# A change to a kernel

A Trainium2 kernel in raw Bass. Each change is traced through the code before it is run; then its result is given, and at the end why.

## The inputs

From the reference program:

~~~python
D_MODEL = 1024
BATCH = 1
SEQ = 1024
DEPTH = 1
DEC_BATCH = 8
DEC_SEQ = 4
PAST_LEN = 2048
PAGE_SIZE = 128
A_HEADS = 4
A_DK = 128
A_DV = 128
A_WIDTH = A_HEADS * A_DK
A_CHUNK = 64
ATT_GROUPS = ((128, 1), (512, 4), (2048, 16))
N_GROUPS = 3
G_HEADS = 4
HEAD_DIM = 128
ATT_WIDTH = N_GROUPS * G_HEADS * HEAD_DIM
ATT_BLOCK = 128
ROT_DIM = HEAD_DIM // 4
ROPE_THETA = 500000.0
SPLITS = (A_WIDTH, 2 * A_WIDTH, 3 * A_WIDTH, 4 * A_WIDTH,
          4 * A_WIDTH + ATT_WIDTH, 4 * A_WIDTH + 2 * ATT_WIDTH, 4 * A_WIDTH + 3 * ATT_WIDTH)
IN_COLS = 4 * A_WIDTH + 3 * ATT_WIDTH + 2 * D_MODEL
P_HEADS = 8
N_KEYS = 128
N_EXPERTS = N_KEYS * N_KEYS
P_QDIM = 256
P_HALF = P_QDIM // 2
P_TOPK = 16
P_BLOCK = 256
EPS = 1e-6
kernel_name = "hgrn2_dilated_window_peer_adaln_step"
_drawn_inputs = setup_inputs
def setup_inputs(seed: int = 0) -> dict:
    key = jax.random.key(seed)
    ks = iter(jax.random.split(key, 32))
    nrm = lambda shape, scale: jax.random.normal(next(ks), shape, jnp.float32) * scale
    gain = lambda shape: 1.0 + nrm(shape, 0.02)
    D = D_MODEL
    return {
        "x_prompt": nrm((BATCH, SEQ, D), 1.0),
        "x_sample": nrm((DEC_BATCH, DEC_SEQ, D), 1.0),
        "cache_kv_g1": nrm((DEPTH, DEC_BATCH, 2, G_HEADS, min(ATT_GROUPS[0][0], PAST_LEN), HEAD_DIM), 1.0),
        "cache_kv_g2": nrm((DEPTH, DEC_BATCH, 2, G_HEADS, min(ATT_GROUPS[1][0], PAST_LEN), HEAD_DIM), 1.0),
        "cache_kv_g3": nrm((DEPTH, DEC_BATCH, 2, G_HEADS, min(ATT_GROUPS[2][0], PAST_LEN), HEAD_DIM), 1.0),
        "state_hgrn": nrm((DEPTH, DEC_BATCH, A_HEADS, A_DK, A_DV), 1.0),
        "c_prompt": nrm((BATCH, D), 1.0),
        "c_sample": nrm((DEC_BATCH, D), 1.0),
        "w_ada": nrm((DEPTH, D, 6 * D), 0.5 * D ** -0.5),
        "b_ada": nrm((DEPTH, 6 * D), 0.02),
        "norm1_w": gain((DEPTH, D)),
        "norm2_w": gain((DEPTH, D)),
        "w_in": nrm((DEPTH, D, IN_COLS), D ** -0.5),
        "lb_logits": nrm((DEPTH + 1, A_WIDTH), 0.5),
        "hgrn_norm_w": gain((DEPTH, A_DV)),
        "q_norm_w": gain((DEPTH, HEAD_DIM)),
        "k_norm_w": gain((DEPTH, HEAD_DIM)),
        "w_branch_a": nrm((DEPTH, A_WIDTH, D), A_WIDTH ** -0.5),
        "w_branch_b": nrm((DEPTH, G_HEADS * HEAD_DIM, D), (G_HEADS * HEAD_DIM) ** -0.5),
        "w_out": nrm((DEPTH, D, D), D ** -0.5),
        "peer_wq": nrm((DEPTH, D, P_HEADS * P_QDIM), D ** -0.5),
        "peer_qn_w": gain((DEPTH, P_QDIM)),
        "peer_k1": nrm((DEPTH, P_HEADS, N_KEYS, P_HALF), P_HALF ** -0.5),
        "peer_k2": nrm((DEPTH, P_HEADS, N_KEYS, P_HALF), P_HALF ** -0.5),
        "peer_u": nrm((DEPTH, N_EXPERTS, D), D ** -0.5),
        "peer_v": nrm((DEPTH, N_EXPERTS, D), P_HEADS ** -0.5),
    }
def setup_inputs(seed=0):
    import zlib
    import numpy as np
    out = dict(_drawn_inputs(seed))
    spreads = {}
    factors = {'cache_kv_g1': 5.8,
     'cache_kv_g2': 5.959,
     'cache_kv_g3': 6.173,
     'norm1_w': 3.011,
     'norm2_w': 20.1,
     'hgrn_norm_w': 8.0,
     'q_norm_w': 8.0,
     'k_norm_w': 4.031,
     'peer_qn_w': 22.854}
    for name, (base, spread) in spreads.items():
        noise = np.random.default_rng([zlib.crc32(name.encode()), seed]).standard_normal(out[name].shape)
        drawn = base * np.exp(spread * noise) if base else spread * noise
        out[name] = __import__('jax').numpy.asarray(drawn.astype(out[name].dtype))
    for name, factor in factors.items():
        out[name] = (out[name] * factor).astype(out[name].dtype)
    return out
~~~

## The kernel

This version passes the check below. Parts that the changes do not touch are left out, as marked.

~~~python
import numpy as np
import concourse.bass as bass
from concourse import mybir
from contextlib import ExitStack
F32 = mybir.dt.float32
F32R = mybir.dt.float32r
U32 = mybir.dt.uint32
I32 = mybir.dt.int32
ALU = mybir.AluOpType
ACT = mybir.ActivationFunctionType
AX_X = mybir.AxisListType.X
P = 128
D = 1024
# ... lines 14 to 19 left out
HEADS, DH = 4, 128
WIDTH = HEADS * DH
GROUPS = ((128, 1), (512, 4), (2048, 16))
ROT = DH // 4
HALF_ROT = ROT // 2
THETA = 500000.0
CHUNK = 32
# ... lines 27 to 32 stand in the diff
START = 1
BLOCK = 512
T_Q, T_F, T_G, T_GATE = 0, WIDTH, 2 * WIDTH, 3 * WIDTH
R_I, R_Q, R_K, R_V = 0, WIDTH, 4 * WIDTH, 7 * WIDTH
class Order:
    def __init__(self, eng, sem):
        self.eng, self.sem, self.n = eng, sem, 0
    def link(self, ins):
        self.n += 1
        ins.then_inc(self.sem, 1)
        self.eng.wait_ge(self.sem, self.n)
    def restart(self):
        if self.n:
            self.eng.sem_clear(self.sem)
        self.n = 0
def wait_apart(eng, sem, value, done_sem, done_value):
    if not isinstance(value, int):
        value = eng.to_reg(value)
    eng.wait_ge(done_sem, done_value)
    eng.wait_ge(sem, value)
def consts_phase(nc, sem, const):
    block_ready = sem("const_parts")
    with nc.Block() as block:
        @block.gpsimd
        def _(pool):
            nc.gpsimd.memset(const["zeros"][:], 0.0)
# ... lines 59 to 62 left out
            nc.gpsimd.affine_select(out=const["ident"][:], in_=const["ident"][:], compare_op=ALU.not_equal,
                                    fill=1.0, base=0, pattern=[[-1, P]], channel_multiplier=1)
            nc.gpsimd.iota(const["iota16"][:], pattern=[[1, TOPK]], base=0, channel_multiplier=0,
                           allow_small_or_imprecise_dtypes=True).then_inc(const["ready"], 3)
def mod_phase(nc, ctx, sem, const, x, dram):
    sb = lambda name, shape, dt=F32: ctx.enter_context(nc.sbuf_tensor(name, shape, dt))
    psum = lambda name, shape: ctx.enter_context(nc.psum_tensor(name, shape, F32))
    R = 1 + DEC_B
# ... lines 71 to 78 left out
    acc = psum("mod_acc", [R, 2, BLOCK])
# ... lines 80 to 86 left out
    def _(sp):
# ... lines 88 to 92 left out
        with sp.Fori(1, N_BLOCKS // 2) as i:
            for s in range(2):
                sp.wait_ge(product_done, 2 * i + s - 1)
                sp.dma_start(w[:, s], w_dram[:, :, bass.ds((2 * i + s) * BLOCK, BLOCK)]).then_inc(w_loaded[s], 16)
    @block.scalar
    def _(act):
        act.wait_ge(c_loaded, 48)
        nc.scalar.activation(silu_c[:], c_rows[:], ACT.Silu).then_inc(silu_done, 1)
        with act.Fori(0, N_BLOCKS // 2) as i:
            for s in range(2):
                act.wait_ge(row_ready, 2 * i + s + 1 + START)
                act.dma_start(dram["mod"][:, bass.ds((2 * i + s) * BLOCK, BLOCK)], out[:, s, :]).then_inc(stored[s], 16)
# ... lines 105 to 107 left out
    def _(pe):
# ... lines 109 to 113 left out
        with pe.Fori(0, N_BLOCKS // 2) as i:
            for s in range(2):
                pe.wait_ge(w_loaded[s], 16 * i + 16)
                wait_apart(pe, row_ready, ((2 * i + s) - 1 if s else 2 * i) + START, c_copied, 1)
                for c in range(DC):
                    ins = nc.tensor.matmul(acc[:, s, :], c_t[:, c, :], w[:, s, c, :], start=(c == 0), stop=(c == DC - 1))
                ins.then_inc(product_done, 1)
    @block.vector
    def _(dve):
        dve.wait_ge(c_turned, 1)
        nc.vector.tensor_copy(c_t[:], c_psum[:]).then_inc(c_copied, 1)
        with dve.Fori(0, N_BLOCKS // 2) as i:
            for s in range(2):
                dve.wait_ge(product_done, 2 * i + s + 1)
                dve.wait_ge(stored[s], 16 * i + START)
                nc.vector.tensor_tensor(out[:, s, :], acc[:, s, :], bias[:, bass.ds((2 * i + s) * BLOCK, BLOCK)],
                                        ALU.add).then_inc(row_ready, 1)
def norm_phase(nc, ctx, sem, const, tag, src_rows, norm_w, mod, shift_at, scale_at, n_hi, n_lo, keep_rows):
    sb = lambda name, shape, dt=F32: ctx.enter_context(nc.sbuf_tensor(name + tag, shape, dt))
# ... lines 133 to 149 left out
    def all_tiles(eng, run):
        with eng.Fori(0, N_PAIRS) as i:
# ... lines 152 to 155 left out
    def _(sp):
# ... lines 157 to 159 left out
        for b in range(DEC_B):
            t = slice(b * DEC_T, (b + 1) * DEC_T)
# ... lines 162 to 168 left out
    def _(act):
        own_order = Order(act, own)
        def run(n, i, s, w):
            act.wait_ge(rows_loaded[s], 16 * i + 16)
            own_order.link(nc.scalar.activation(junk[0:w, :], rows[0:w, s, :], ACT.Square, accum_out=stat[0:w, s, 0:1]))
            nc.scalar.activation(stat[0:w, s, 1:2], stat[0:w, s, 0:1], ACT.Sqrt, bias=const["eps"][0:w, :],
                                 scale=1.0 / D).then_inc(root_done, 1)
            if keep_rows is not None:
# ... lines 177 to 180 left out
        if keep_rows is not None:
# ... lines 182 to 184 left out
    def _(dve):
# ... lines 186 to 193 left out
        def run(n, i, s, w):
            gain, shift = (scale_p, shift_p) if w == P else (scale_s, shift_s)
            dve.wait_ge(root_done, n + 1)
            order.link(nc.vector.reciprocal(stat[0:w, s, 2:3], stat[0:w, s, 1:2]))
            if keep_rows is not None:
# ... lines 199 to 203 left out
            part = (slice(None), slice(None), bass.ds(n * P, w))
            order.link(nc.vector.tensor_copy(n_hi[part], turned[:, s, :, 0:w]))
            nc.vector.tensor_tensor(n_lo[part], turned[:, s, :, 0:w], n_hi[part].bitcast(F32), ALU.subtract).then_inc(copied, 1)
# ... lines 207 to 216 left out
def project_phase(nc, ctx, sem, const, n_hi, n_lo, x, consts, dram, new_state_p, new_state_s):
    sb = lambda name, shape, dt=F32: ctx.enter_context(nc.sbuf_tensor(name, shape, dt))
    psum = lambda name, shape: ctx.enter_context(nc.psum_tensor(name, shape, F32))
# ... lines 220 to 253 left out
    update = psum("state_update", [P, 2, WIDTH])
    out = psum("o_out", [P, HEADS, P])
    SLOTS = 3
# ... lines 257 to 262 left out
    acc = psum("h_acc", [P, SLOTS, BLOCK])
# ... lines 264 to 282 left out
    units_of = lambda kind: T_UNITS if kind == "T" else R_UNITS
# ... lines 284 to 286 left out
    assert LOOP_FROM % 2 == 0 and N_P % 2 == 0
# ... lines 288 to 290 left out
    def all_blocks(eng, run):
        before = 0
        for n, (_, kind, to, beside) in enumerate(FIRST):
            run(n, n % 2, n // 2, kind, to, before, before // SLOTS, beside)
            before += len(units_of(kind))
        r = len(R_UNITS)
        with eng.Fori(0, N_PAIRS) as i:
# ... lines 298 to 302 left out
        for n, (_, kind, to, beside) in enumerate(LAST, LOOP_FROM + N_P):
            run(n, n % 2, n // 2, kind, to, before, before // SLOTS, beside)
            before += len(units_of(kind))
        return before
    def all_tiles(eng, run):
        with eng.Fori(0, N_PAIRS) as i:
# ... lines 309 to 313 left out
    s_cols = slice(SEQ, TOK)
# ... lines 315 to 317 left out
    def _(sp):
# ... lines 319 to 328 left out
        with nc.allow_non_contiguous_dma("one bound for each key column"):
# ... lines 330 to 333 left out
        def run(n, s, w_round, kind, to, before, thirds, beside):
            if beside is not None and beside != "sample states":
                if isinstance(beside, tuple):
                    tile, tile_round, slot = beside
                    sp.wait_ge(normed_done, tile + START)
                    load_tile(bass.ds(tile * P, P), P, slot)
# ... lines 340 to 342 left out
            for u, unit in enumerate(units_of(kind)):
                sp.wait_ge(unit_copied, before + (u + 1))
                if kind == "T":
# ... lines 346 to 348 left out
                else:
                    t, k = unit
                    sp.dma_start(dram["h_r"][t * P:t * P + k, bass.ds(to * BLOCK, BLOCK)],
                                 stage[0:k, u % SLOTS, :]).then_inc(h_stored[u % SLOTS], 16)
            if isinstance(n, int) and n == LOOP_FROM - 1:
                for k in range(SLOTS):
                    sp.wait_ge(h_stored[k], 16 * ((before + len(units_of(kind))) // SLOTS))
# ... lines 356 to 359 left out
    def _(pool):
# ... lines 361 to 365 left out
        def split(n, s):
            for k in range(DC // W_PART):
                c = slice(k * W_PART, (k + 1) * W_PART)
                pool.dma_start(w_part[:], w_dram[:, c, bass.ds(n * BLOCK, BLOCK)]).then_inc(w_loaded, 16)
# ... lines 370 to 374 left out
                pool.sem_clear(split_own)
            pool.sem_inc(w_split, 1)
        def run(n, s, w_round, kind, to, before, thirds, beside):
# ... lines 378 to 381 left out
            if isinstance(beside, tuple):
                tile, tile_round, slot = beside
                store(tile, slot, P, bass.ds(tile * P, P))
# ... lines 385 to 397 left out
    def _(act):
# ... lines 399 to 417 left out
        def roots(n, n_cols):
            act.wait_ge(sums_done, n + 1)
            nc.scalar.activation(root[:, :, 0:n_cols], sums[:, :, 0:n_cols], ACT.Sqrt, bias=const["eps"][:, :],
                                 scale=1.0 / DH).then_inc(roots_done, 1)
        def run(n, s, w_round, kind, to, before, thirds, beside):
# ... lines 423 to 432 left out
            for u, unit in enumerate(units_of(kind)):
# ... lines 434 to 437 left out
                nc.scalar.copy(stage[0:p, u % SLOTS, 0:k], acc[0:p, u % SLOTS, 0:k]).then_inc(unit_copied, 1)
# ... lines 439 to 445 left out
        link = order.link
# ... lines 447 to 641 left out
def rotate_phase(nc, ctx, sem, const, x, consts, dram, qk_t):
    sb = lambda name, shape, dt=F32: ctx.enter_context(nc.sbuf_tensor(name, shape, dt))
    NH = 2 * len(GROUPS) * HEADS
    PART = 4
    SLOTS = 3
# ... lines 647 to 651 left out
    weights = sb("qk_weights", [P, 2, DH])
# ... lines 653 to 661 left out
    N_PARTS = NH // PART
# ... lines 663 to 670 left out
    def _(sp):
        sp.dma_start(weights[:, 0, :], x["q_norm_w"].broadcast_to([P, DH])).then_inc(weights_in, 16)
        sp.dma_start(weights[:, 1, :], x["k_norm_w"].broadcast_to([P, DH])).then_inc(weights_in, 16)
        def run(n, i, s, w):
            wait_apart(sp, part_turned, n * N_PARTS + START, weights_in, 32)
            sp.wait_ge(kept[s], i * 16 + START)
            sp.dma_start(raw[0:w, s].rearrange("p a b -> p (a b)"), dram["h_r"][bass.ds(n * P, w), R_Q:R_V]).then_inc(loaded[s], 16)
            sp.dma_start(rot[0:w, s].rearrange("p a b -> p (a b)"), consts["rot"][bass.ds(n * P, w), :]).then_inc(loaded[s], 16)
        all_tiles(sp, run)
    @block.scalar
    def _(act):
        order = Order(act, act_own)
        def measure(n, i, s):
# ... lines 684 to 689 left out
            nc.scalar.activation(roots[:, s, :], sums[:, s, :], ACT.Sqrt, bias=const["eps"][:], scale=1.0 / DH).then_inc(roots_ready, 1)
            order.restart()
        def run(n, i, s, w):
# ... lines 693 to 695 left out
            act.dma_start(dram["qk"][bass.ds(n * P, w), :], raw[0:w, s].rearrange("p a b -> p (a b)")).then_inc(kept[s], 16)
            for part in range(N_PARTS):
                act.wait_ge(part_turned, n * N_PARTS + ((SLOTS - 1) * N_PARTS + part + 1) + START)
                nc.scalar.copy(qk_t[:, part * PART:(part + 1) * PART, bass.ds(n * P, w)],
                               turned[:, part % 2, :, 0:w]).then_inc(part_copied, 1)
# ... lines 701 to 705 left out
    def _(dve):
        order = Order(dve, own)
        link = order.link
        nc.vector.memset(mark[:, 0:1], 0.0).then_inc(part_turned, (SLOTS - 1) * N_PARTS)
        nc.vector.memset(mark[:, 1:2], 0.0).then_inc(rows_ready, 1)
        dve.wait_ge(weights_in, 32)
        def run(n, i, s, w):
# ... lines 713 to 716 left out
            for j in range(2):
                half = raw[0:w, s, j * (NH // 2):(j + 1) * (NH // 2), :]
# ... lines 719 to 732 left out
    def _(pe):
        def run(n, i, s, w):
            pe.wait_ge(rows_ready, n + 2)
            for part in range(N_PARTS):
                if not (isinstance(n, int) and n == 0 and part < 2):
                    pe.wait_ge(part_copied, n * N_PARTS + max(part - 1, 0) + START)
# ... lines 739 to 747 left out
def attention_phase(nc, ctx, sem, const, consts, dram, qk_t, caches, s_t, new_kv_p, new_kv_s):
    sb = lambda name, shape, dt=F32: ctx.enter_context(nc.sbuf_tensor(name, shape, dt))
    psum = lambda name, shape: ctx.enter_context(nc.psum_tensor(name, shape, F32))
    SCALE = float(DH) ** -0.5
# ... lines 752 to 791 left out
    def rows_of(table, g, m, i, s, before):
        if g == 0:
            return [(slice(0, P), table[bass.ds((m - 1) * P if before else m * P, P), :])]
        if g == 1:
            half = table.rearrange("(j i r) c -> j r i c", r=GROUPS[1][1], i=P)[s - 1 if before else s]
# ... lines 797 to 892 left out
        link = order.link
# ... lines 894 to 921 left out
    def _(act):
        def pair(n, p, g, m, i, befores):
            for s in range(2):
                k = 1 + befores[s]
                act.wait_ge(top_ready, n + s + 1)
                for h in range(HEADS):
                    ins = nc.scalar.activation(masked[:, s, h, 0:k, :], masked[:, s, h, 0:k, :], ACT.Exp, bias=top[:, s, 1, h:h + 1],
                                               scale=SCALE, accum_out=result[:, s, h, DH + 1:DH + 2])
# ... lines 930 to 945 left out
    before = np.where(t[None] >= t[:, None], 0.0, MASKED)
# ... lines 947 to 954 left out
def merge_phase(nc, ctx, sem, const, caches, consts, dram, qk_t, s_t):
    sb = lambda name, shape, dt=F32: ctx.enter_context(nc.sbuf_tensor(name, shape, dt))
    psum = lambda name, shape: ctx.enter_context(nc.psum_tensor(name, shape, F32))
    SCALE = float(DH) ** -0.5
    G = len(GROUPS)
# ... lines 960 to 976 left out
    exps_ready, probs_ready, s_turned_done, copied, added = sem("s_exps_ready"), sem("s_probs_ready"), sem("s_p_turned"), sem("s_p_copied"), sem("s_values_added")
# ... lines 978 to 981 left out
    scale = sb("merge_scale", [P, 2, G, HEADS])
# ... lines 983 to 1005 left out
    def _(sp):
        sp.dma_start(mask[:].rearrange("p a b -> p (a b)"), consts["mask_sample"]).then_inc(consts_in, 16)
        sp.dma_start(v_new[:].rearrange("p a b -> p (a b)"), dram["h_r"][SEQ:TOK, R_V:R_V + G * WIDTH]).then_inc(consts_in, 16)
        def run(n, i, s):
            sp.wait_ge(merged_ready, n + START)
            for g in range(G):
                sp.dma_start(parts[:, s, g].rearrange("p h d -> p (h d)"), dram["att"][g][bass.ds(n * P, P), :]).then_inc(in_[s], 16)
# ... lines 1013 to 1021 left out
    def _(dve):
        order = Order(dve, s_own)
        link = order.link
# ... lines 1025 to 1029 left out
        dve.wait_ge(exps_ready, 1)
# ... lines 1031 to 1036 left out
        link = order.link
        nc.vector.memset(mark[:], 0.0).then_inc(merged_ready, 1)
        def run(n, i, s):
# ... lines 1040 to 1043 left out
            nc.vector.tensor_tensor(scale[:, s], tops, top[:, s, :].unsqueeze(1).broadcast_to([P, G, HEADS]), ALU.subtract).then_inc(shifted, 1)
# ... lines 1045 to 1048 left out
            link(nc.vector.tensor_tensor(scale[:, s], scale[:, s], den[:].unsqueeze(1).broadcast_to([P, G, HEADS]), ALU.mult))
            for g in range(G):
                part = parts[:, s, g, :, 0:DH]
                ins = nc.vector.tensor_tensor(part, part, scale[:, s, g, :].unsqueeze(2).broadcast_to([P, HEADS, DH]), ALU.mult)
# ... lines 1053 to 1063 left out
    def _(act):
        act.wait_ge(shift_ready, 1)
        nc.scalar.activation(probs[:], probs[:], ACT.Exp, bias=stat[:, 1:2], scale=SCALE, accum_out=stat[:, 2:3]).then_inc(exps_ready, 1)
        def run(n, i, s):
            act.wait_ge(shifted, n + 1)
            nc.scalar.activation(scale[:, s], scale[:, s], ACT.Exp).then_inc(exps, 1)
            act.wait_ge(out_ready, n + 1)
            act.dma_start(dram["ob_t"][:, bass.ds(n * P, P)].rearrange("(h p) t -> p h t", p=P), out[:, s]).then_inc(stored[s], 16)
# ... lines 1072 to 1078 left out
    def _(pe):
# ... lines 1080 to 1093 left out
        nc.tensor.matmul(summed[:], const["zeros"][:, 0:P], const["zeros"][:, 0:P], start=True, stop=False).then_inc(added, 1)
        pe.wait_ge(copied, 1)
        pe.wait_ge(consts_in, 32)
        for g in range(G):
            for h in range(HEADS):
                r = slice(h * S_TOK, (h + 1) * S_TOK)
# ... lines 1100 to 1122 left out
        nc.tensor.matmul(summed[:], const["zeros"][:, 0:P], const["zeros"][:, 0:P], start=False, stop=True).then_inc(summed_done, 1)
def mix_phase(nc, ctx, sem, const, x, dram, src_rows):
    sb = lambda name, shape, dt=F32: ctx.enter_context(nc.sbuf_tensor(name, shape, dt))
    psum = lambda name, shape: ctx.enter_context(nc.psum_tensor(name, shape, F32))
    NB = SEQ // BLOCK
    w_a, w_b, w_o = sb("w_branch_a", [P, HEADS, D]), sb("w_branch_b", [P, HEADS, D]), sb("w_out", [P, DC, D])
# ... lines 1129 to 1144 left out
    def all_blocks(eng, run):
        with eng.Fori(0, NB) as i:
            run(i, bass.ds(i * BLOCK, BLOCK), BLOCK, i * (BLOCK // P), BLOCK // P)
        run(NB, slice(SEQ, TOK), S_TOK, SEQ // P, 1)
# ... lines 1149 to 1152 left out
    def _(sp):
        for dst, src in ((w_a, "w_branch_a"), (w_b, "w_branch_b")):
# ... lines 1155 to 1166 left out
    def _(act):
        act.dma_start(w_o[:], x["w_out"][0].rearrange("(c p) n -> p c n", p=P)).then_inc(w_out_in, 16)
# ... lines 1169 to 1171 left out
        def run(i, cols, n, before, count):
# ... lines 1173 to 1175 left out
            for t, at, s, w in tiles(before, count, n):
                act.wait_ge(x1_ready, at + 2 + START)
                act.dma_start(dram["x1"][bass.ds(at * P, w), :], rows_out[0:w, s, :]).then_inc(stored[s], 16)
# ... lines 1179 to 1184 left out
        link = order.link
# ... lines 1186 to 1206 left out
    def _(pe):
        pe.wait_ge(w_in_, 32)
        def run(i, cols, n, before, count):
# ... lines 1210 to 1220 left out
            for t, at, s, w in tiles(before, count, n):
                pe.wait_ge(x1_ready, at + START)
                for half in range(D // BLOCK):
                    for c in range(DC):
                        ins = nc.tensor.matmul(out[0:w, s, half * BLOCK:(half + 1) * BLOCK], mix[:, c, t * P:t * P + w],
                                               w_o[:, c, half * BLOCK:(half + 1) * BLOCK], start=(c == 0), stop=(c == DC - 1))
                ins.then_inc(out_done, 1)
        all_blocks(pe, run)
def query_phase(nc, ctx, sem, const, x, dram, n_hi, n_lo):
    sb = lambda name, shape, dt=F32: ctx.enter_context(nc.sbuf_tensor(name, shape, dt))
    psum = lambda name, shape: ctx.enter_context(nc.psum_tensor(name, shape, F32))
    QD = 2 * P
# ... lines 1233 to 1243 left out
    acc = psum("peer_q_acc", [P, 3, BLOCK])
# ... lines 1245 to 1257 left out
    w_dram = x["peer_wq"][0].rearrange("(c p) n -> p c n", p=P)
    def heads(eng, query, norm, rest):
        query(0, 0, 0, 0)
        query(0, 0, 0, 1)
        with eng.Fori(0, PH // 2 - 1) as i:
# ... lines 1263 to 1274 left out
    def _(sp):
        sp.dma_start(keys[:, 0], x["peer_k1"][0].rearrange("h n d -> n h d")).then_inc(keys_in, 16)
        sp.dma_start(keys[:, 1], x["peer_k2"][0].rearrange("h n d -> n h d")).then_inc(keys_in, 16)
        with nc.allow_non_contiguous_dma("a weight for each column"):
            sp.dma_start(key_w[:], x["peer_qn_w"].rearrange("a (j p) -> p (a j)", p=P)).then_inc(keys_in, 16)
        def query(h, i, s, j):
# ... lines 1281 to 1284 left out
            sp.dma_start(w[:, s], w_dram[:, :, bass.ds(h * QD, QD)]).then_inc(w_in_[s], 16)
        heads(sp, query, lambda h, s: None, lambda h, s: None)
    @block.gpsimd
    def _(pool):
        def query(h, i, s, j):
# ... lines 1290 to 1295 left out
            pool.sem_clear(split_own)
        heads(pool, query, lambda h, s: None, lambda h, s: None)
    @block.tensor
    def _(pe):
# ... lines 1300 to 1307 left out
        def query(h, i, s, j):
# ... lines 1309 to 1311 left out
            for k, (t0, n) in enumerate(PIECES):
                for c in range(DC):
                    for e, (w_part, n_part) in enumerate(((w_lo, n_hi), (w_hi, n_lo), (w_hi, n_hi))):
                        ins = nc.tensor.matmul(acc[:, k, 0:n], w_part[:, s, c, j * P:(j + 1) * P], n_part[:, c, t0:t0 + n],
# ... lines 1316 to 1326 left out
        def rest(h, s):
            for t in range(N_TILES):
# ... lines 1329 to 1332 left out
                for j in range(2):
                    ins = nc.tensor.matmul(scores[0:width(t), t % 3, j * P:(j + 1) * P], q_t[:, s, j, t * P:t * P + width(t)],
                                           keys_t[:, bass.ds(h, 1), j, :].rearrange("p a n -> p (a n)"), start=True, stop=True)
# ... lines 1336 to 1338 left out
    def _(dve):
        order = Order(dve, own)
        link = order.link
# ... lines 1342 to 1346 left out
        def query(h, i, s, j):
# ... lines 1348 to 1350 left out
            for k, (t0, n) in enumerate(PIECES):
                dve.wait_ge(q_done, h * 6 + (3 * j + k + 1) + START)
                nc.vector.tensor_copy(q_t[:, s, j, t0:t0 + n], acc[:, k, 0:n]).then_inc(q_copied, 1)
        def norm(h, s):
# ... lines 1355 to 1357 left out
            link(nc.vector.reciprocal(stat[:, 1, 0:N_TILES - 1], stat[:, 0, 0:N_TILES - 1]))
            nc.vector.reciprocal(stat[0:S_TOK, 1, N_TILES - 1:], stat[0:S_TOK, 0, N_TILES - 1:]).then_inc(rstd_done, 1)
# ... lines 1360 to 1371 left out
    def _(act):
# ... lines 1373 to 1378 left out
        def norm(h, s):
# ... lines 1380 to 1382 left out
            nc.scalar.activation(stat[:, 0, 0:N_TILES - 1], sums[:, 0:N_TILES - 1], ACT.Sqrt, bias=const["eps"][:], scale=1.0 / QD)
            nc.scalar.activation(stat[0:S_TOK, 0, N_TILES - 1:], sums[0:S_TOK, N_TILES - 1:], ACT.Sqrt, bias=const["eps"][0:S_TOK, :],
                                 scale=1.0 / QD).then_inc(roots_done, 1)
        def rest(h, s):
            for t in range(N_TILES):
# ... lines 1388 to 1390 left out
                act.dma_start(dram["scores"][bass.ds(at, n_cols), :], stage[0:n_cols, t, :]).then_inc(stored[t], 16)
# ... lines 1392 to 1394 left out
def sample_constants():
    rows = np.arange(P) % S_TOK
    b, t = rows // DEC_T, rows % DEC_T
    nb, nt = np.arange(S_TOK) // DEC_T, np.arange(S_TOK) % DEC_T
    mask = np.zeros((P, len(GROUPS), P + S_TOK), np.float32)
    mask[:, 0, :P] = np.where(np.arange(P)[None] >= t[:, None], 0.0, MASKED)
    same = nb[None] == b[:, None]
    mask[:, 0, P:] = np.where(same & (nt[None] <= t[:, None]), 0.0, MASKED)
    mask[:, 1:, P:] = np.where(same & (nt[None] == t[:, None]), 0.0, MASKED)[:, None]
    return {"mask_sample": mask.reshape(P, -1)}
def peer_phase(nc, ctx, sem, const, x, dram, out_prompt, out_sample):
    sb = lambda name, shape, dt=F32: ctx.enter_context(nc.sbuf_tensor(name, shape, dt))
    psum = lambda name, shape: ctx.enter_context(nc.psum_tensor(name, shape, F32))
    FOLD = P // S_TOK
# ... lines 1409 to 1414 stand in the diff
    best_idx = sb("best_idx", [P, 2, TOPK], U32)
    best_idx_f = sb("best_idx_f", [P, 2, TOPK])
    cand = sb("cand", [P, TOPK, TOPK])
    cand_rest = sb("cand_rest", [P, TOPK, TOPK])
    top_val = sb("top_val", [P, TOPK])
    sel = sb("sel", [P, TOPK], U32)
    sel_halves = sb("sel_halves", [P, 2, TOPK], U32)
    sel_halves_f = sb("sel_halves_f", [P, 2, TOPK])
    onehot = sb("onehot", [P, 2, TOPK, TOPK])
    picked = sb("picked", [P, 2, TOPK])
    top_all = sb("top_all", [P, N_STEPS * TOPK])
    less_max = sb("less_max", [P, N_STEPS])
    exp_all = sb("exp_all", [P, N_STEPS * TOPK])
# ... lines 1428 to 1435 stand in the diff
    n2_rows = sb("n2_rows", [P, D])
    x1_rows = sb("x1_rows", [P, D])
# ... lines 1438 to 1445 stand in the diff
    iota16, ident, zeros, consts_ready = const["iota16"], const["ident"], const["zeros"], const["ready"]
    scores_loaded = sem("scores_loaded")
    scores_read = sem("scores_read")
# ... lines 1449 to 1456 stand in the diff
    weights_ready = sem("weights_ready")
    diag_ready = sem("diag_ready")
    sum_ready = sem("sum_ready")
    sum_copied = sem("sum_copied")
    n2_loaded = sem("n2_loaded")
    x1_loaded = sem("x1_loaded")
    gates_loaded = sem("gates_loaded")
    fold_ready = sem("fold_ready")
    y_ready = sem("y_ready")
    y_stored = sem("y_stored")
    dve_own = sem("peer_dve_own")
    pool_own = sem("peer_pool_own")
    act_own = sem("peer_act_own")
    of = lambda g: bass.ds(g * TOPK, TOPK)
    one = lambda g: bass.ds(g, 1)
    block = ctx.enter_context(nc.Block())
    @block.sync
    def _(sp):
        def load_scores(g):
            sp.dma_start(score_pair[:].rearrange("p a b -> p (a b)"),
                         dram["scores"][bass.ds(g * P, P), :]).then_inc(scores_loaded, 16)
        def load_scores_of(steps):
            with sp.Fori(steps[0], steps[1]) as g:
                sp.wait_ge(scores_read, g + AHEAD)
                load_scores(g + AHEAD)
        def load_n2(t, w):
            sp.dma_start(n2_rows[0:w, :], dram["n2"][bass.ds(t * P, w), :]).then_inc(n2_loaded, 16)
        def load_x1(t, w):
            sp.dma_start(x1_rows[0:w, :], dram["x1"][bass.ds(t * P, w), :]).then_inc(x1_loaded, 16)
        def turn_x1(t, w):
            sp.wait_ge(y_ready, t)
            sp.dma_start(out_prompt[bass.ds((t - 1) * P, P), :], x1_rows[:]).then_inc(y_stored, 16)
# ... lines 1489 to 1500 left out
        sp.wait_ge(u_free, RING + PH * TOPK)
        load_n2(1, P)
        with sp.Fori(1, N_TILES - 2) as t:
            load_scores_of((t * PH, t * PH + PH))
            sp.wait_ge(u_free, (t + 1) * (PH * TOPK) + RING)
# ... lines 1506 to 1508 left out
        sp.wait_ge(u_free, S_FIRST * TOPK + RING)
        for k in range(FOLD):
            sp.dma_start(n2_rows[k * S_TOK:(k + 1) * S_TOK, :], dram["n2"][SEQ:TOK, :]).then_inc(n2_loaded, 16)
        turn_x1(N_TILES - 2, P)
        turn_x1(N_TILES - 1, S_TOK)
        sp.wait_ge(y_ready, N_TILES)
        sp.dma_start(out_sample, x1_rows[0:S_TOK, :]).then_inc(y_stored, 16)
# ... lines 1516 to 1546 stand in the diff
        def link(ins):
            own[0] += 1
            ins.then_inc(dve_own, 1)
            dve.wait_ge(dve_own, own[0])
        def relink():
            dve.sem_clear(dve_own)
            own[0] = 0
        nc.vector.memset(act_now[:], 0.0).then_inc(u_free, RING)
        dve.wait_ge(consts_ready, 3)
# ... lines 1556 to 1561 left out
        def pick_experts(g):
            wait_apart(dve, scores_loaded, g * 16 + 16, consts_ready, 3)
# ... lines 1564 to 1580 left out
            nc.vector.tensor_copy(top_all[:, of(g)], top_val[:, :])
            nc.vector.tensor_scalar(less_max[:, one(g)], top_val[:, 0:1], -1.0, None, ALU.mult).then_inc(tops_ready, 1)
# ... lines 1583 to 1589 left out
            for j in range(2):
                link(nc.vector.tensor_tensor(
                    onehot[:, j], onehot[:, j],
                    best_idx_f[:, j].unsqueeze(1).broadcast_to([P, TOPK, TOPK]), ALU.mult))
            link(nc.vector.tensor_reduce(picked[:], onehot[:], AX_X, ALU.add))
# ... lines 1595 to 1620 stand in the diff
            wait_apart(dve, x1_loaded, 16 * t + 16, consts_ready, 3)
            dve.wait_ge(sum_copied, t + 1)
            link(nc.vector.tensor_tensor(moe_sum[0:w, :], moe_sum[0:w, :], gate[0:w, :], ALU.mult))
            nc.vector.tensor_tensor(x1_rows[0:w, :], x1_rows[0:w, :], moe_sum[0:w, :], ALU.add).then_inc(y_ready, 1)
            relink()
# ... lines 1626 to 1628 left out
        wait_apart(dve, gates_loaded, 16 * (1 + DEC_B), consts_ready, 3)
        dve.wait_ge(n2_loaded, 16)
        steps(0, PH, True)
        with dve.Fori(1, N_TILES - 1) as t:
            wait_apart(dve, n2_loaded, t * 16 + 16, consts_ready, 3)
# ... lines 1634 to 1636 left out
        steps(S_FIRST, N_STEPS, False)
# ... lines 1638 to 1640 left out
    def _(act):
        act.wait_ge(consts_ready, 3)
        def exps(g):
            act.wait_ge(tops_ready, g + 1)
            nc.scalar.activation(exp_all[:, of(g)], top_all[:, of(g)], ACT.Exp, bias=less_max[:, one(g)],
                                 accum_out=den_all[:, one(g)]).then_inc(exps_ready, 1)
        def steps(first, end, pattern, more):
# ... lines 1648 to 1660 stand in the diff
                act.wait_ge(y_ready, t)
            nc.scalar.activation(moe_sum[0:w, :], acc[0:w].rearrange("p a b -> p (a b)"), ACT.Copy).then_inc(sum_copied, 1)
        exps(0)
        steps(0, PH, ident, True)
        copy_sum(0, P)
        with act.Fori(1, N_TILES - 1) as t:
# ... lines 1667 to 1669 left out
        steps(S_FIRST, N_STEPS - 1, fold, True)
        steps(N_STEPS - 1, N_STEPS, fold, False)
        copy_sum(N_TILES - 1, S_TOK)
    @block.tensor
    def _(pe):
        pe.wait_ge(consts_ready, 3)
# ... lines 1676 to 1682 stand in the diff
                    nc.tensor.matmul(acc[:, c, :], zeros[:, 0:P], zeros[:, :], start=True, stop=False)
# ... lines 1684 to 1692 stand in the diff
                ins = nc.tensor.matmul(acc[:, c, :], zeros[:, 0:P], zeros[:, :], start=False, stop=True)
            ins.then_inc(sum_ready, 1)
        tile(0, 0, PH, P)
        with pe.Fori(1, N_TILES - 1) as t:
            tile(t, t * PH, t * PH + PH, P)
        tile(N_TILES - 1, S_FIRST, N_STEPS, S_TOK)
def build(nc, x, consts, outs):
    y_p, y_s, kv1_p, kv2_p, kv3_p, state_p, kv1_s, kv2_s, kv3_s, state_s = outs
    scratch = lambda name, shape: nc.dram_tensor(name, shape, F32, kind="Internal").ap()
# ... lines 1702 to 1714 left out
    x_rows = lambda n, w: x_s if w == S_TOK else x["x_prompt"][0][bass.ds(n * P, P), :]
    x1_rows = lambda n, w: dram["x1"][bass.ds(n * P, w), :]
    n2_rows = lambda n, w: dram["n2"][bass.ds(n * P, w), :]
    with ExitStack() as whole:
        held = []
        def sem(name, start=0):
            held.append(nc.alloc_semaphore(name=name))
            if start:
                nc.sync.sem_inc(held[-1], start)
            return held[-1]
# ... lines 1725 to 1730 left out
        keep = lambda name, shape: whole.enter_context(nc.sbuf_tensor(name, shape, F32))
        const = {"ident": keep("ident", [P, P]), "zeros": keep("zeros", [P, BLOCK]), "ones": keep("ones", [P, P]),
                 "eps": keep("eps", [P, 1]), "iota16": keep("iota16", [P, TOPK]), "ready": nc.alloc_semaphore(name="consts_ready")}
# ... lines 1734 to 1743 left out
            phase(merge_phase, caches, consts, dram, qk_t, s_t)
        phase(mix_phase, x, dram, x_rows)
        with nc.sbuf_tensor("n2_hi", [P, DC, TOK], F32R) as n2_hi, nc.sbuf_tensor("n2_lo", [P, DC, TOK], F32R) as n2_lo:
            phase(norm_phase, "_2", x1_rows, x["norm2_w"], dram["mod"], 3 * D, 4 * D, n2_hi, n2_lo, n2_rows)
            phase(query_phase, x, dram, n2_hi, n2_lo)
# ... lines 1749 to 1755 stand in the diff
    import concourse.bacc as bacc
    from concourse.bass_utils import run_bass_kernel_spmd
    nc = bacc.Bacc("TRN2", target_bir_lowering=False, num_devices=1)
    arrays, x, consts = {}, {}, {}
    for name in INPUTS:
# ... lines 1761 to 1766 stand in the diff
    outs = [nc.dram_tensor(f"out_{i}", shape, F32, kind="ExternalOutput").ap() for i, shape in enumerate(OUTPUTS)]
    build(nc, x, consts, outs)
    r = run_bass_kernel_spmd(nc, [arrays], core_ids=[0])
    return tuple(r.results[0][f"out_{i}"] for i in range(len(OUTPUTS)))
~~~

## The check

Each version is built for the chip and then run in the instruction-level simulator with its race detector on. The run must end, and the outputs must be finite and agree with the reference within bounds. A version can fail by a data race, a semaphore race, a deadlock, NaN or inf, wrong values, a read of memory that it has not written, or a refusal by the build. The simulator fills memory that was never written with NaN and refuses most reads of bytes that still belong to an earlier tile.

## Change 1, to the kernel above

~~~diff
--- before.py
+++ after.py
@@ -27,6 +27,8 @@
 N_CH = P // CHUNK
 PH, TOPK, N_KEYS = 8, 16, 128
 RING = 8
+SLOTS_UV = 16
+PART_K = 4
 EPS = 1e-6
 LOWEST = -3.0e38
 MASKED = -1.0e30
@@ -1409,6 +1411,8 @@
     S_FIRST = (N_TILES - 1) * PH
     N_STEPS = S_FIRST + PH // FOLD
     AHEAD = 2
+    N_PARTS = TOPK // PART_K
+    assert TOPK == SLOTS_UV
     score_pair = sb("score_pair", [P, 2, N_KEYS])
     score_rest = sb("score_rest", [P, 2, N_KEYS])
     best_val = sb("best_val", [P, 2, TOPK])
@@ -1428,8 +1432,7 @@
     den_all = sb("den_all", [P, N_STEPS])
     idx_all = sb("idx_all", [P, N_STEPS * TOPK], U32)
     weight_all = sb("weight_all", [P, N_STEPS * TOPK])
-    idx_u_now = sb("idx_u_now", [P, TOPK], U32)
-    idx_v_now = sb("idx_v_now", [P, TOPK], U32)
+    idx_now = sb("idx_now", [P, TOPK], U32)
     act_now = sb("act_now", [P, TOPK])
     gelu_now = sb("gelu_now", [P, TOPK])
     den_now = sb("den_now", [P, 2])
@@ -1438,8 +1441,7 @@
     moe_sum = sb("moe_sum", [P, D])
     gate2_p = sb("gate2_p", [P, D])
     gate2_s = sb("gate2_s", [P, D])
-    u_ring = sb("u_ring", [P, RING, D])
-    v_ring = sb("v_ring", [P, RING, D])
+    uv_ring = sb("uv_ring", [P, SLOTS_UV, 2 * D])
     diag = sb("diag", [P, RING, P])
     fold = sb("fold", [P, S_TOK])
     acc = psum("peer_acc", [P, 2, 512])
@@ -1449,8 +1451,7 @@
     picks_ready = sem("picks_ready")
     tops_ready = sem("tops_ready")
     exps_ready = sem("exps_ready")
-    u_landed = [sem(f"u_landed{s}") for s in range(RING)]
-    v_landed = [sem(f"v_landed{s}") for s in range(RING)]
+    uv_landed = [sem(f"uv_landed{s}") for s in range(SLOTS_UV)]
     u_free = sem("u_free")
     v_free = sem("v_free")
     gelu_ready = sem("gelu_ready")
@@ -1516,31 +1517,20 @@
         sp.wait_ge(y_stored, 16 * N_TILES)
     @block.gpsimd
     def _(pool):
-        def gathers(u, v):
+        def gathers(g):
             for k in range(TOPK):
                 if k % RING == 0:
                     half = slice(k, k + RING)
-                    if u is not None:
-                        pool.wait_ge(picks_ready, u + 1)
-                        nc.gpsimd.tensor_copy(idx_u_now[:, half], idx_all[:, bass.ds(u * TOPK + k, RING)]).then_inc(pool_own, 1)
-                    if v is not None:
-                        nc.gpsimd.tensor_copy(idx_v_now[:, half], idx_all[:, bass.ds(v * TOPK + k, RING)]).then_inc(pool_own, 1)
-                    pool.wait_ge(pool_own, (u is not None) + (v is not None))
+                    pool.wait_ge(picks_ready, g + 1)
+                    nc.gpsimd.tensor_copy(idx_now[:, half], idx_all[:, bass.ds(g * TOPK + k, RING)]).then_inc(pool_own, 1)
+                    pool.wait_ge(pool_own, 1)
                     pool.sem_clear(pool_own)
-                if u is not None:
-                    wait_apart(pool, u_free, u * TOPK + (k + 1), consts_ready, 3)
-                    nc.gpsimd.indirect_dma_start(
-                        u_ring[:, k % RING, :], None, x["peer_u"][0],
-                        bass.IndirectOffsetOnAxis(ap=idx_u_now[:, k:k + 1], axis=0)).then_inc(u_landed[k % RING], 16)
-                if v is not None:
-                    wait_apart(pool, v_free, v * TOPK + (k + 1), consts_ready, 3)
-                    nc.gpsimd.indirect_dma_start(
-                        v_ring[:, k % RING, :], None, x["peer_v"][0],
-                        bass.IndirectOffsetOnAxis(ap=idx_v_now[:, k:k + 1], axis=0)).then_inc(v_landed[k % RING], 16)
-        gathers(0, None)
-        with pool.Fori(1, N_STEPS) as g:
-            gathers(g, g - 1)
-        gathers(None, N_STEPS - 1)
+                wait_apart(pool, v_free, g * TOPK + (k + 1), consts_ready, 3)
+                nc.gpsimd.indirect_dma_start(
+                    uv_ring[:, k % SLOTS_UV, :], None, x["peer_uv"][0],
+                    bass.IndirectOffsetOnAxis(ap=idx_now[:, k:k + 1], axis=0)).then_inc(uv_landed[k % SLOTS_UV], 16)
+        with pool.Fori(0, N_STEPS) as g:
+            gathers(g)
     @block.vector
     def _(dve):
         own = [0]
@@ -1595,26 +1585,30 @@
             nc.vector.scalar_tensor_tensor(
                 out=idx_all[:, of(g)], in0=picked[:, 0, :], scalar=float(N_KEYS),
                 in1=picked[:, 1, :], op0=ALU.mult, op1=ALU.add).then_inc(picks_ready, 1)
-        def dots(g):
-            for k in range(TOPK):
-                dve.wait_ge(u_landed[k % RING], g * (16 * TOPK // RING) + (k // RING + 1) * 16)
+        def dots(g, part):
+            for k in range(part * PART_K, (part + 1) * PART_K):
+                dve.wait_ge(uv_landed[k % SLOTS_UV], g * 16 + 16)
                 nc.vector.scalar_tensor_tensor(
-                    out=u_ring[:, k % RING, :], in0=u_ring[:, k % RING, :], scalar=1.0, in1=n2_rows[:, :],
+                    out=uv_ring[:, k % SLOTS_UV, 0:D], in0=uv_ring[:, k % SLOTS_UV, 0:D], scalar=1.0, in1=n2_rows[:, :],
                     op0=ALU.mult, op1=ALU.mult, accum_out=act_now[:, k:k + 1]).then_inc(u_free, 1)
-        def weights(g):
-            dve.wait_ge(exps_ready, g + 1)
-            link(nc.vector.reciprocal(den_now[:, 0:1], den_all[:, one(g)]))
-            dve.wait_ge(gelu_ready, g + 1)
+        def weights(g, part):
+            if part == 0:
+                dve.wait_ge(exps_ready, g + 1)
+                link(nc.vector.reciprocal(den_now[:, 0:1], den_all[:, one(g)]))
+            ks = slice(part * PART_K, (part + 1) * PART_K)
+            now = bass.ds(g * TOPK + part * PART_K, PART_K)
+            dve.wait_ge(gelu_ready, g * N_PARTS + (part + 1))
             nc.vector.scalar_tensor_tensor(
-                out=weight_all[:, of(g)], in0=gelu_now[:, :], scalar=den_now[:, 0:1], in1=exp_all[:, of(g)],
+                out=weight_all[:, now], in0=gelu_now[:, ks], scalar=den_now[:, 0:1], in1=exp_all[:, now],
                 op0=ALU.mult, op1=ALU.mult).then_inc(weights_ready, 1)
-            dve.wait_ge(weights_ready, g + 1)
         def steps(first, end, pick):
             with dve.Fori(first, end) as g:
-                dots(g)
+                for part in range(N_PARTS):
+                    dots(g, part)
+                    weights(g, part)
                 if pick:
                     pick_experts(g + AHEAD)
-                weights(g)
+                dve.wait_ge(weights_ready, g * N_PARTS + N_PARTS)
                 link(nc.vector.tensor_copy(den_now[:, 1:2], den_now[:, 0:1]))
                 relink()
         def residual(t, w, gate):
@@ -1648,13 +1642,15 @@
             with act.Fori(first, end) as g:
                 if more:
                     exps(g + 1)
-                act.wait_ge(u_free, g * TOPK + (TOPK + RING))
-                nc.scalar.activation(gelu_now[:], act_now[:], ACT.Gelu_apprx_tanh).then_inc(gelu_ready, 1)
-                act.wait_ge(weights_ready, g + 1)
-                for k in range(TOPK):
-                    act.wait_ge(v_free, g * TOPK + (k + 1))
-                    nc.scalar.activation(diag[:, k % RING, 0:pattern.shape[1]], pattern[:], ACT.Copy,
-                                         scale=weight_all[:, bass.ds(g * TOPK + k, 1)]).then_inc(diag_ready, 1)
+                for part in range(N_PARTS):
+                    ks = slice(part * PART_K, (part + 1) * PART_K)
+                    act.wait_ge(u_free, g * TOPK + (ks.stop + RING))
+                    nc.scalar.activation(gelu_now[:, ks], act_now[:, ks], ACT.Gelu_apprx_tanh).then_inc(gelu_ready, 1)
+                    act.wait_ge(weights_ready, g * N_PARTS + (part + 1))
+                    for k in range(ks.start, ks.stop):
+                        act.wait_ge(v_free, g * TOPK + (k + 1 + SLOTS_UV - RING))
+                        nc.scalar.activation(diag[:, k % RING, 0:pattern.shape[1]], pattern[:], ACT.Copy,
+                                             scale=weight_all[:, bass.ds(g * TOPK + k, 1)]).then_inc(diag_ready, 1)
         def copy_sum(t, w):
             act.wait_ge(sum_ready, t + 1)
             if not (isinstance(t, int) and t == 0):
@@ -1676,7 +1672,7 @@
         def tile(t, first, end, w):
             if isinstance(t, int) and t == 0:
                 nc.tensor.matmul(acc[:, 0, :], zeros[:, 0:P], zeros[:, :], start=True, stop=False)
-                nc.tensor.matmul(acc[:, 1, :], zeros[:, 0:P], zeros[:, :], start=True, stop=False).then_inc(v_free, RING)
+                nc.tensor.matmul(acc[:, 1, :], zeros[:, 0:P], zeros[:, :], start=True, stop=False).then_inc(v_free, SLOTS_UV)
             else:
                 pe.wait_ge(sum_copied, t)
                 for c in range(2):
@@ -1684,9 +1680,9 @@
             with pe.Fori(first, end) as g:
                 for k in range(TOPK):
                     pe.wait_ge(diag_ready, g * TOPK + (k + 1))
-                    pe.wait_ge(v_landed[k % RING], g * (16 * TOPK // RING) + (k // RING + 1) * 16)
+                    pe.wait_ge(uv_landed[k % SLOTS_UV], g * 16 + 16)
                     for c in range(2):
-                        ins = nc.tensor.matmul(acc[0:w, c, :], diag[:, k % RING, 0:w], v_ring[:, k % RING, c * 512:(c + 1) * 512],
+                        ins = nc.tensor.matmul(acc[0:w, c, :], diag[:, k % RING, 0:w], uv_ring[:, k % SLOTS_UV, D + c * 512:D + (c + 1) * 512],
                                                start=False, stop=False)
                     ins.then_inc(v_free, 1)
             for c in range(2):
@@ -1749,7 +1745,7 @@
         phase(peer_phase, x, dram, y_p[0], y_s.rearrange("b t d -> (b t) d"))
 INPUTS = ["x_prompt", "x_sample", "cache_kv_g1", "cache_kv_g2", "cache_kv_g3", "state_hgrn", "c_prompt", "c_sample",
           "w_ada", "b_ada", "norm1_w", "norm2_w", "w_in", "lb_logits", "hgrn_norm_w", "q_norm_w", "k_norm_w",
-          "w_branch_a", "w_branch_b", "w_out", "peer_wq", "peer_qn_w", "peer_k1", "peer_k2", "peer_u", "peer_v"]
+          "w_branch_a", "w_branch_b", "w_out", "peer_wq", "peer_qn_w", "peer_k1", "peer_k2"]
 OUTPUTS = [(1, SEQ, D), (DEC_B, DEC_T, D)] + [(1, 1, 2, HEADS, min(w, SEQ), DH) for w, _ in GROUPS] + \
     [(1, 1, HEADS, DH, DH)] + [(1, DEC_B, 2, HEADS, DEC_T, DH)] * 3 + [(1, DEC_B, HEADS, DH, DH)]
 def kernel(**inputs):
@@ -1761,6 +1757,9 @@
         a = np.ascontiguousarray(inputs[name])
         arrays["in_" + name] = a
         x[name] = nc.dram_tensor("in_" + name, a.shape, mybir.dt.from_np(a.dtype), kind="ExternalInput").ap()
+    uv = np.concatenate([np.asarray(inputs["peer_u"]), np.asarray(inputs["peer_v"])], axis=2)
+    arrays["in_peer_uv"] = uv
+    x["peer_uv"] = nc.dram_tensor("in_peer_uv", uv.shape, mybir.dt.from_np(uv.dtype), kind="ExternalInput").ap()
     for name, a in {**shape_constants(), **attention_constants(), **sample_constants()}.items():
         arrays["c_" + name] = a
         consts[name] = nc.dram_tensor("c_" + name, a.shape, mybir.dt.from_np(a.dtype), kind="ExternalInput").ap()
~~~

### Trace

1. The diff, hunk by hunk.
 - Constants `SLOTS_UV = 16`, `PART_K = 4`; in the phase `N_PARTS = 4` and an assert.
 - SBUF: `idx_u_now`/`idx_v_now` become one `idx_now`; `u_ring`/`v_ring` become `uv_ring [P, 16, 2048]`.
 - Semaphores: `u_landed[8]` and `v_landed[8]` become `uv_landed[16]`.
 - Pool: one gather per (g, k) from `peer_uv`; it waits on `v_free` only.
 - DVE: `dots` and `weights` work in four parts; `pick_experts` moves after them.
 - ACT: gelu and diag in four parts, with a new `v_free` count.
 - PE: `v_free` starts with 16; the moving operand is at column `D + c*512`.
 - Host: `peer_u` and `peer_v` joined on axis 2, new input `in_peer_uv`.

2. Space. `uv_ring` is 16·2048·4 = 131072 bytes per partition, where the two rings took 65536. With N_STEPS = 66, the four `*_all` arrays of 66·16 take 16896, the five D-wide rows 20480, `diag` 4096, and the remaining printed buffers and constants about 11 KiB. The total is near 184000 bytes against roughly 212992 usable by the Trainium skill's SBUF page. About 28 KiB is free. The semaphore count is unchanged at 16 for the landed set.

3. Host table. u and v are [1, 16384, 1024]; the join gives [1, 16384, 2048], and `[0]` gives rows of 8 KiB. A row index picks u in columns 0..1023 and v in 1024..2047. DVE reads `0:D`, PE reads `D + c*512` for c = 0, 1, ending at 2048. Both names come from the same expert index, as before. The operand of 512 fp32 fits the matmul limit.

4. Ring slot reuse. Could gather (g+1, k) overwrite a slot in use? The wait is `v_free >= 16(g+1)+k+1`, with 16 from the zero matmul, so 16g+k+1 real matmul pairs are done, which includes (g, k). For g=0, k=15 the value is 16: met at once. For g=1, k=0 it is 17: matmul (0,0) done. For g=65, k=15 it is 1056: (64,15) done. The DVE also writes `uv_ring[:, k, 0:D]` in place. Matmul (g,k) waited on `diag_ready`, ACT issued that diag after `weights_ready >= 4g+part+1`, and DVE gave that after a gelu which ACT ran after `u_free >= 16g+ks.stop+8`. With 8 initial counts, dot k is complete. The chain closes the slot.

5. Landed counts. Slot k gets one DMA a step, so after step g it is 16(g+1). DVE and PE both wait for `g*16+16`. The next increment follows the matmul, hence both waits. No two gathers share a semaphore in flight.

6. `diag` reuse. ACT waits `v_free >= 16g+k+1+16-8`, so 16g+k-7 matmuls are done, the last being number 16g+k-8, the former user of slot k%8. At g=0, k=7 the value is 16, met; at k=8 it is 17, matmul 0 done. Correct.

7. Small buffers. `act_now[:, k]` is rewritten in step g+1 after DVE has waited on gelu of the same part in g. `gelu_now[:, ks]` is rewritten after ACT waited on that part's `weights_ready`. `den_now[:, 0:1]` is rewritten after `weights_ready >= 4g+4`, and its first read follows a `link`. `dve_own` starts each step at 1 in `weights` part 0, continues through picks and the copy, then `relink` clears it after the last linked wait. The counts hold.

8. Deadlock. Part 0 of g=0 needs gathers 0..3 (free at once), `exps_ready >= 1` (`exps(0)` precedes the steps), then gelu, weights, diags, matmuls. ACT's `exps(g+1)` needs picks of g+1, made in DVE step g-1 with AHEAD = 2, or presumably ahead of the loop in lines left out. For their ring slots, gathers of g+1 need only matmuls of g. At a tile edge PE waits on `sum_copied` after finishing all matmuls of the old tile, and gathers are already free to run. No cycle appears in the printed lines. SP's `u_free` thresholds keep their 8 start.

9. `idx_now`. Who protects the indices of a gather still in flight? The copy `idx_now[:, half] <- idx_all[...]` is preceded only by `picks_ready >= g+1` and by whatever Pool waited on before. In the old code, before half 0 of step u was overwritten, Pool had passed `u_free >= 16(u-1)+16`; with 8 initial counts, dots 0..7 of step u-1 were complete, so precisely the gathers that used half 0 had landed. Half 1 was likewise covered by the wait at k=7. `v_free` gave the same for the v indices.

10. The new counts. Before half 0 of g+1 is overwritten, the last wait was `v_free >= 16g+16` at k=15 of step g. With 16 initial counts, this means 16g matmuls: only step g-1 is complete. Gathers (g, 0..7) have been issued from half 0, and Pool has observed none of their `uv_landed`. Example g=0: all sixteen gathers pass at once; then step 1 copies over `idx_now[:, 0:8]` as soon as `picks_ready` is 2. Example g=1: the k=15 wait is 32, giving matmuls of step 0 only; gathers (1, 0..7) are unobserved. `picks_ready >= g+2` comes from DVE step g-1 and orders nothing about gathers of g. Half 1 in step g+1 follows `v_free >= 16(g+1)+8`, which proves matmuls up to (g,7), not gathers (g, 8..15).

11. Does anything else order it? `pool_own` at k=8 shows the half 1 copy is complete. The Trainium skill's DMA page says SWDGE descriptors for indirect DMAs are generated on Q7 cores, so if the index is consumed there, the earlier gathers' index reads are probably over by then. If the index operand counts as read until the DMA completes, nothing orders the overwrite. The skill does not state when an indirect DMA has finished with its index operand; it names the completion semaphore as a DMA's ordering. The old halves were protected exactly to completion; that protection went with the 8-deep count.

12. Weighing. Slots, diag, parts, table and space close. The one protection lost is `idx_now` against gathers in flight, on every step from 1 on. The finding depends on the index read being held to the DMA's completion, so it is a serious but not certain fault. The forecast is a data race on `idx_now`, with a pass the near alternative.

Verdict before the run: it fails with a data race (chance of passing: 47 in 100).

### Result

The version failed with a data race.

~~~text
RaceCondition: Single-core race (core 0)
WRITE(idx_now) without proper synchronization with prior op READ(idx_now) that updates uv_landed0 to 16, but this WRITE only waited on uv_landed0 >= 0 since its last clear or decrement (1513 increments before that are not counted).
Prior Instruction I-11355 :  PL DMACopy out=[dt.float32@uv_ring_set:[[32768, 128], [1, 2048]]] in=[dt.float32@in_peer_uv_set:[[2048, 16384], [1, 2048]], dt.uint32@idx_now_set:[[16, 128], [1, 1]], R[Pool_last_index_11353]] queue=qPoolDynamic mode=Copy oob_is_err=True cce_op=AluOpType.bypass single_packet=False ant_dge_precooked=False  update:S[uv_landed0]+=16
Current Instruction I-11340 :  PL TensorCopy out=[dt.uint32@idx_now_set:[[16, 128], [1, 8]]] in=[dt.uint32@idx_all_set:R[Pool_tmp_11345][[1056, 128], [1, 8]]]  update:S[peer_pool_own]++1
~~~

## Trying a fix

Step 10 found it: I-11340 is the copy into `idx_now[:, half]`, I-11355 the earlier gather that read it and raises `uv_landed0`. The repair must order each half's copy after its eight old gathers; matmul (g-1, k+7) proves them, at `v_free >= g * TOPK + k + RING`.

~~~diff
--- before.py
+++ after.py
@@ -1522,4 +1522,5 @@
                 if k % RING == 0:
                     half = slice(k, k + RING)
+                    wait_apart(pool, v_free, g * TOPK + k + RING, consts_ready, 3)
                     pool.wait_ge(picks_ready, g + 1)
                     nc.gpsimd.tensor_copy(idx_now[:, half], idx_all[:, bass.ds(g * TOPK + k, RING)]).then_inc(pool_own, 1)
~~~

With 16 initial counts, the wait proves matmuls through (g-1, k+7); PE passed each of those gathers' `uv_landed` first. Both halves are covered. At g=0 the counts are 8 and 16, so start-up proceeds. The matmuls awaited need only gathers already issued, so no cycle forms, and the half's last gather already needed this count. No space is added. The remaining risk is a second fault in the reordered parts or left-out lines. Chance of passing: 88 in 100.

The patched version passed the check.

The pass confirms that the added `v_free` wait closes the reported race on `idx_now`, and that no second fault showed in the check; it was not run on a chip. The patch cures the fault and keeps the change. It gives up some prefetch: the first gather of a half now waits for the eight matmuls of step g-1 up to (g-1, k+7), not only for its own slot.

## Why change 1 failed

The rule is the one the message applies: a gather's read of its index operand lasts until its completion increment is known to have landed, here through a chain of waits. Before the change `u_free` and `v_free` started at `RING` = 8, so when a half was overwritten, the waits Pool had already passed proved that half's eight dots and eight matmul pairs of the trip before. Harm on a chip is unclear and not run; the Trainium skill's DMA page has Q7 cores build the SWDGE descriptors.

The trace in hindsight. The forecast was right. Steps 9 and 10 decided it, and their counts hold: for g = 1 the wait of 32 less 16 initial counts gives 16 matmuls, which are those of step 0. Step 8 leaned on left-out lines for the first picks; the patched version's pass shows no deadlock in the check. Step 11 held the index reads "probably over" only if the index is consumed on the Q7 cores; the result settles that doubt for the check, not for the chip.

To carry over. When a ring is deepened and its free counter starts higher, recount what the same wait proves for every other buffer that relied on it, here the index tile of gathers whose completion Pool has not observed.
